# Stacked high/low operands for the score and value products of chunk attention, with a new recombination path for the attention output

A Trainium2 kernel in raw Bass, reviewed for correctness before it was run.

## The reference

~~~python
import jax, jax.numpy as jnp
from jax import lax
import numpy as np
D_MODEL = 1024
BATCH = 1
SEQ = 1024
DEPTH = 2
CHUNK = 64
N_MIXERS = 2
EPS = 1e-6
SGU_BLOCK = 128
GMLP_HIDDEN = 2 * D_MODEL
SGU_GROUPS = 8
SGU_GROUP_DIM = GMLP_HIDDEN // SGU_GROUPS
N_HEADS = 16
HEAD_DIM = D_MODEL // N_HEADS
LEFT_CHUNKS = 8
BAND = (LEFT_CHUNKS + 1) * CHUNK
REL_MIN = -(CHUNK - 1)
REL_MAX = 128
N_REL = REL_MAX - REL_MIN + 1
D_FF = -(-(8 * D_MODEL) // (3 * 256)) * 256
N_A = (DEPTH + 1) // 2
N_B = DEPTH // 2
kernel_name = "hybrid_gmlp_chunkattn_trunk"
def rms_norm(x, g):
    xf = x.astype(jnp.float32)
    y = xf * lax.rsqrt(jnp.mean(xf * xf, axis=-1, keepdims=True) + EPS)
    return (y * g.astype(jnp.float32)).astype(x.dtype)
def gmlp_mixer(h, w_in, v_gain, w_s, b_s, w_out):
    bsz, seq, _ = h.shape
    uv = jax.nn.gelu(h @ w_in)
    u, v = jnp.split(uv, 2, axis=-1)
    v = rms_norm(v, v_gain)
    nb = seq // SGU_BLOCK
    v = v.reshape(bsz, nb, SGU_BLOCK, SGU_GROUPS, SGU_GROUP_DIM)
    pos = jnp.arange(SGU_BLOCK)
    mask = (pos[None, :] // CHUNK) <= (pos[:, None] // CHUNK)
    w = w_s * mask.astype(w_s.dtype)[None]
    v = jnp.einsum('gpq,bnqgc->bnpgc', w, v) + b_s.T[None, None, :, :, None]
    y = u * v.reshape(bsz, seq, GMLP_HIDDEN)
    return y @ w_out
def chunk_attention(h, w_qkv, rel_bias, w_out):
    bsz, seq, _ = h.shape
    nc = seq // CHUNK
    qkv = (h @ w_qkv).reshape(bsz, seq, 3, N_HEADS, HEAD_DIM)
    q, k, v = qkv[:, :, 0], qkv[:, :, 1], qkv[:, :, 2]
    pad = LEFT_CHUNKS * CHUNK
    kp = jnp.pad(k, ((0, 0), (pad, 0), (0, 0), (0, 0)))
    vp = jnp.pad(v, ((0, 0), (pad, 0), (0, 0), (0, 0)))
    qi = jnp.arange(CHUNK)[:, None]
    kj = jnp.arange(BAND)[None, :]
    rel_idx = jnp.clip(qi - (kj - pad), REL_MIN, REL_MAX) - REL_MIN
    bias = rel_bias[:, rel_idx].astype(jnp.float32)
    scale = HEAD_DIM ** -0.5
    def one_chunk(c):
        start = c * CHUNK
        qc = lax.dynamic_slice_in_dim(q, start, CHUNK, axis=1)
        kc = lax.dynamic_slice_in_dim(kp, start, BAND, axis=1)
        vc = lax.dynamic_slice_in_dim(vp, start, BAND, axis=1)
        s = jnp.einsum('bqhd,bkhd->bhqk', qc, kc).astype(jnp.float32) * scale + bias
        valid = kj >= pad - start
        s = jnp.where(valid[None, None], s, -jnp.inf)
        p = jax.nn.softmax(s, axis=-1).astype(vc.dtype)
        return jnp.einsum('bhqk,bkhd->bqhd', p, vc)
    o = lax.map(one_chunk, jnp.arange(nc))
    o = jnp.moveaxis(o, 0, 1).reshape(bsz, seq, N_HEADS * HEAD_DIM)
    return o @ w_out
def swiglu(h, w_gate, w_up, w_down):
    return (jax.nn.silu(h @ w_gate) * (h @ w_up)) @ w_down
def setup_inputs(seed: int = 0) -> dict:
    key = jax.random.key(seed)
    ks = jax.random.split(key, 16)
    f32 = jnp.float32
    def nrm(k, shape, scale):
        return jax.random.normal(k, shape, f32) * scale
    return {
        "x": jax.random.normal(ks[0], (BATCH, SEQ, D_MODEL), f32),
        "norm_mix_g": 1.0 + nrm(ks[1], (DEPTH, D_MODEL), 0.05),
        "norm_ffn_g": 1.0 + nrm(ks[2], (DEPTH, D_MODEL), 0.05),
        "final_g": 1.0 + nrm(ks[3], (D_MODEL,), 0.05),
        "a_w_in": nrm(ks[4], (N_A, D_MODEL, 2 * GMLP_HIDDEN), D_MODEL ** -0.5),
        "a_v_gain": 1.0 + nrm(ks[5], (N_A, GMLP_HIDDEN), 0.05),
        "a_w_s": nrm(ks[6], (N_A, SGU_GROUPS, SGU_BLOCK, SGU_BLOCK), 0.5 * SGU_BLOCK ** -0.5),
        "a_b_s": 1.0 + nrm(ks[7], (N_A, SGU_GROUPS, SGU_BLOCK), 0.1),
        "a_w_out": nrm(ks[8], (N_A, GMLP_HIDDEN, D_MODEL), GMLP_HIDDEN ** -0.5),
        "b_w_qkv": nrm(ks[9], (N_B, D_MODEL, 3 * N_HEADS * HEAD_DIM), D_MODEL ** -0.5),
        "b_rel_bias": nrm(ks[10], (N_B, N_HEADS, N_REL), 0.5),
        "b_w_out": nrm(ks[11], (N_B, N_HEADS * HEAD_DIM, D_MODEL), (N_HEADS * HEAD_DIM) ** -0.5),
        "ffn_w_gate": nrm(ks[12], (DEPTH, D_MODEL, D_FF), D_MODEL ** -0.5),
        "ffn_w_up": nrm(ks[13], (DEPTH, D_MODEL, D_FF), D_MODEL ** -0.5),
        "ffn_w_down": nrm(ks[14], (DEPTH, D_FF, D_MODEL), D_FF ** -0.5),
    }
def reference(x, norm_mix_g, norm_ffn_g, final_g, a_w_in, a_v_gain, a_w_s, a_b_s,
              a_w_out, b_w_qkv, b_rel_bias, b_w_out, ffn_w_gate, ffn_w_up, ffn_w_down):
    for i in range(DEPTH):
        j = i // N_MIXERS
        hn = rms_norm(x, norm_mix_g[i])
        if i % N_MIXERS == 0:
            x = x + gmlp_mixer(hn, a_w_in[j], a_v_gain[j], a_w_s[j], a_b_s[j], a_w_out[j])
        else:
            x = x + chunk_attention(hn, b_w_qkv[j], b_rel_bias[j], b_w_out[j])
        hn = rms_norm(x, norm_ffn_g[i])
        x = x + swiglu(hn, ffn_w_gate[i], ffn_w_up[i], ffn_w_down[i])
    return rms_norm(x, final_g)
_drawn_inputs = setup_inputs
def setup_inputs(seed=0):
    import zlib
    import numpy as np
    out = dict(_drawn_inputs(seed))
    spreads = {}
    factors = {'a_v_gain': 4.039}
    for name, (base, spread) in spreads.items():
        noise = np.random.default_rng([zlib.crc32(name.encode()), seed]).standard_normal(out[name].shape)
        drawn = base * np.exp(spread * noise) if base else spread * noise
        out[name] = __import__('jax').numpy.asarray(drawn.astype(out[name].dtype))
    for name, factor in factors.items():
        out[name] = (out[name] * factor).astype(out[name].dtype)
    return out
~~~

## The kernel before

This version passed the check below.

Parts that the change does not touch are left out, as marked.

~~~python
from contextlib import ExitStack
import concourse.bass as bass
from concourse import mybir
F32 = mybir.dt.float32
F32R = mybir.dt.float32r
ALU = mybir.AluOpType
ACT = mybir.ActivationFunctionType
P = 128
SEQ = 1024
D = 1024
KT = D // P
HALF = SEQ // 2
NH2 = SEQ // HALF
UNIT = 1024
CHUNK = 64
EPS = 1e-6
GMLP = 2 * D
GROUPS = 8
GDIM = GMLP // GROUPS
BLOCKS = SEQ // P
CB = GMLP // 512
HEADS = 16
HD = D // HEADS
PAIRS = HEADS // 2
LEFT = 8 * CHUNK // P
WIN = (LEFT + 1) * P
N_REL = 192
SHIFT = P
SPLIT = 512 - SHIFT
REV = WIN + P - 1
MASKED = -1e30
D_FF = 2816
CHUNKS = D_FF // (2 * P)
Y_DVE = 5
RAW = 2
RING = 6
U_V = CB * 4
U_G = GROUPS * 4
U_F = CHUNKS * 6
U_B = PAIRS * 4
B_V, B_G = 0, U_V
B_F1 = B_G + U_G
B_B = B_F1 + U_F
B_F2 = B_B + U_B
UNITS = B_F2 + U_F
def ge(eng, sem, value):
    if isinstance(value, int) and value <= 0:
        return
# ... lines 49 to 54 left out
def trunk(nc, x_t, gains, v_gain, w_s_t, b_s, rel_rev, ident_d, w_units, out_t):
    v_scratch = nc.dram_tensor("v_scratch", [BLOCKS, P, GMLP], F32).ap()
    rel_scratch_t = nc.dram_tensor("rel_scratch", [HEADS, REV], F32)
    rel_scratch = rel_scratch_t.ap()
    with ExitStack() as ctx:
        def sb(name, shape, dt=F32, at=ctx):
            return at.enter_context(nc.sbuf_tensor(name, shape, dt))
        def sem(name):
            return ctx.enter_context(nc.semaphore(name))
        bank = [ctx.enter_context(nc.psum_tensor(f"bank{i}", [P, 512], F32)) for i in range(4)]
        scores = ctx.enter_context(nc.psum_tensor("scores", [P, 1024], F32))
        probs_t = ctx.enter_context(nc.psum_tensor("probs_t", [P, 1024], F32))
# ... lines 67 to 98 left out
            ws_raw = sb("ws_raw", [P, P], F32, a)
            ws_hi = sb("ws_hi", [P, P], F32R, a)
            ws_lo = sb("ws_lo", [P, P], F32R, a)
            bs = sb("bs", [P, P], F32, a)
        with ExitStack() as f:
            w_hi += [sb(f"w_hi{i}", [P, UNIT], F32R, f) for i in (4, 5)]
            w_lo += [sb(f"w_lo{i}", [P, UNIT], F32R, f) for i in (4, 5)]
            h_hi = sb("h_hi", [P, 2, SEQ], F32R, f)
            h_lo = sb("h_lo", [P, 2, SEQ], F32R, f)
        q_hi = sb("q_hi", [P, SEQ], F32R)
        q_lo = sb("q_lo", [P, SEQ], F32R)
        k_hi = sb("k_hi", [P, SEQ], F32R)
        k_lo = sb("k_lo", [P, SEQ], F32R)
        vz_hi = sb("vz_hi", [P, BLOCKS, 2, P], F32R)
        vz_lo = sb("vz_lo", [P, BLOCKS, 2, P], F32R)
        bias = sb("bias", [P, 2, WIN])
        prob = [sb(f"prob{i}", [P, WIN]) for i in range(2)]
        pt_hi += [sb("pt_hi1", [P, 2 * WIN // P, P], F32R)]
        pt_lo += [sb("pt_lo1", [P, 2 * WIN // P, P], F32R)]
        o_hi = sb("o_hi", [P, HALF], F32R)
        o_lo = sb("o_lo", [P, HALF], F32R)
        rel = v_raw[0][0:HEADS, :, :].rearrange("p t n -> p (t n)")[:, 0:N_REL]
        rel_pad = v_raw[1][0:HEADS, :, :].rearrange("p t n -> p (t n)")[:, 0:REV]
        taken, step_begun = sem("taken"), sem("step_begun")
        small_in = sem("small_in")
        rel_in, rel_padded, rel_out = sem("rel_in"), sem("rel_padded"), sem("rel_out")
        x_in = [[sem(f"x_in{h}_{k}") for k in range(KT)] for h in range(NH2)]
        consts = sem("consts")
        raw_in = [sem(f"raw_in{i}") for i in range(RAW)]
# ... lines 128 to 146 left out
                self.down = sem(name + "_down")
                self.added = sem(name + "_added")
        hid = {"G": Hidden("g"), "F1": Hidden("f1"), "F2": Hidden("f2")}
        p_done, p_read = sem("p_done"), sem("p_read")
        p_hi = sem("p_hi")
        qk_done, biased, neg_done, exp_done = sem("qk_done"), sem("biased"), sem("neg_done"), sem("exp_done")
        inv_done, normed, t_done = sem("inv_done"), sem("normed"), sem("t_done")
        pt_hi_done, pt_lo_done, pv_done = sem("pt_hi_done"), sem("pt_lo_done"), sem("pv_done")
        o_hi_done, o_lo_done = sem("o_hi_done"), sem("o_lo_done")
        bias_in, bias_masked, vz_zero = sem("bias_in"), sem("bias_masked"), sem("vz_zero")
        y_full, y_pool = sem("y_full"), sem("y_pool")
        y_gained = sem("y_gained")
        y_out = sem("y_out")
        def r32(ap):
            return ap.bitcast(F32)
        def toks(h):
            return slice(h * HALF, (h + 1) * HALF)
        NORMS = ["load", "G", "F1", "B", "F2"]
        def x_final(eng, n, h, k):
# ... lines 166 to 168 left out
            elif before == "B":
                eng.wait_ge(p_read, p_number(PAIRS - 1, f"out{h}", k) + 1)
            else:
                its = GROUPS if before == "G" else CHUNKS
# ... lines 173 to 177 left out
        def mean_bank(n, h):
            return bank[4 + h] if NORMS[n] in ("load", "B") else bank[4 * h]
        def out_events(name, lo, hi):
            return [((name, n), n % 2) for n in range(lo, hi)]
        order = {-1: [(("q", 0), 2)]}
# ... lines 183 to 197 left out
        P_BODY = len(order[1])
        def by_pair(table, it, event):
# ... lines 200 to 202 left out
            return it * P_BODY + (table[1, event] - P_BODY)
        def p_number(it, what, i=0):
            return by_pair(number, it, (what, i))
        def p_bank(it, what, i=0):
            return bank_of[it if isinstance(it, int) else 1, (what, i)]
        V_1 = {0: (0, 1, 2), 1: (3, 4, 5, 6), 2: (7,)}
        OUT1P = {3: (0, 1), 4: (2,), 5: (3, 4), 6: (5,), 7: (6, 7)}
        OUT0 = {11: (0,), 12: (1,), 13: (2,), 14: (3,), 15: (4,), 16: (5,), 17: (6,), 18: (7,)}
        NEXT_Q = [{8: (0,), 9: (1, 2), 11: (3, 4), 13: (5, 6), 14: (7,)}, {16: (0,), 17: (1, 2, 3), 18: (4, 5)}]
        def step(s):
            return 2 * (s // 4) + s % 2, s % 4 // 2
        def window(s):
            return max(0, LEFT - step(s)[0]) * P
        def pt_tiles(pt, s):
            return pt[s // 2 % 2][:, s % 2 * (WIN // P) + window(s) // P:(s % 2 + 1) * (WIN // P), :]
        def flipped(ap):
            return ap.rearrange("p (t c) -> p t c", c=P)[:, :, ::-1]
        def tiled(ap):
            return ap.rearrange("p (t c) -> p t c", c=P)
        def in_heads(vz, h, view=lambda ap: ap):
            return view(vz[:, 4 * h:4 * h + 4, :, :]).rearrange("p t a (b c) -> p t (a b) c", c=HD)[:, :, 0::3, :]
        def by_head(ap):
            return ap[:, :].rearrange("p (t a c) -> p t a c", t=4, a=2)
        block = ctx.enter_context(nc.Block())
        @block.sync
        def _(sp):
            def unit(u, r, split):
                ge(sp, w_split, split)
                src = w_units[u] if isinstance(u, int) else w_units[bass.ds(u, 1), :, :].rearrange("u p n -> (u p) n")
                sp.dma_start(raw[r][:, :], src).then_inc(raw_in[r], 16)
            def load_x(h):
                for k in range(KT):
                    sp.dma_start(x[:, k, toks(h)], x_t[k][:, toks(h)]).then_inc(x_in[h][k], 16)
            load_x(0)
            sp.dma_start(gain[:, :, :], gains).then_inc(small_in, 16)
# ... lines 238 to 248 left out
            for k in range(KT):
                sp.wait_ge(y_pool, k + 1)
                sp.dma_start(out_t[k][:, toks(0)], x[:, k, toks(0)]).then_inc(y_out, 16)
            for k in [0, 1, 5, 2, 3, 6, 4, 7]:
                if k < Y_DVE:
                    sp.wait_ge(y_full, k + 1)
                else:
                    sp.wait_ge(y_pool, KT + k - Y_DVE + 1)
                sp.dma_start(out_t[k][:, toks(1)], x[:, k, toks(1)]).then_inc(y_out, 16)
            sp.wait_ge(y_out, 16 * NH2 * KT)
        @block.gpsimd
        def _(pool):
            def split(u, r, loads, slot):
                pool.wait_ge(raw_in[r], loads)
                pool.sem_inc(taken)
                pool.tensor_scalar(w_hi[slot][:, :], raw[r][:, :], 1.0, 1.0, ALU.mult, ALU.mult).then_inc(w_split, 1)
                pool.wait_ge(w_split, u * 2 + 1)
                pool.tensor_tensor(w_lo[slot][:, :], raw[r][:, :], r32(w_hi[slot][:, :]),
                                   ALU.subtract).then_inc(w_split, 1)
            def units(base, count, per, used, peeled=1):
                def one(it):
# ... lines 270 to 282 left out
            def used_g(it, s):
                if isinstance(it, int):
                    pool.wait_ge(v_done, CB * BLOCKS)
                elif s < 2:
                    pool.wait_ge(hid["G"].mm, it * 4 + (s - 1))
                else:
                    pool.wait_ge(hid["G"].down, it * 16)
            def used_f(name):
                def used(it, s):
                    if not isinstance(it, int):
                        if s < 4:
                            pool.wait_ge(hid[name].mm, it * 4 + (s // 2 - 1))
                        else:
                            pool.wait_ge(hid[name].down, it * 16)
# ... lines 297 to 330 left out
        def _(pe):
# ... lines 332 to 370 left out
            def hidden(name, u0, per, it, last, norm, event, hi, lo, hooks):
# ... lines 372 to 383 left out
                def down(h, ahead=0):
                    if name == "G":
                        pe.wait_ge(v_gelu, CB * BLOCKS)
                    if h == 0:
                        pe.wait_ge(w_split, (it * per + (u0 + per - 1)) * 2 + 2)
                    if ahead:
                        pe.wait_ge(s.lo, it * 4 + (2 * h + 1))
                    for n in range(ahead):
                        share(h, n, 0)
                    pe.wait_ge(s.lo, it * 4 + (2 * h + 2))
                    for n in range(KT):
                        for f in range(2 if n >= ahead else 0):
# ... lines 396 to 413 left out
            def gmlp_event(it, h, f, s, hooks):
                def u(f):
                    pe.wait_ge(v_gelu, (CB - 1) * BLOCKS + 2 * f + 2)
                    project([bank[2 * f + 1][:, :]], f, it * 4 + (B_G + f), h, 0, None, hooks)
                start = isinstance(it, int) and it == 0 and h == 0
# ... lines 419 to 433 left out
            def fill(it, what, i=0):
                ge(pe, p_read, by_pair(before, it, (what, i)) + 1)
                return p_bank(it, what, i)
            def part(it, what, h, k, unit, slot):
                if k == 0:
                    fill(it, what, h)
                    pe.wait_ge(w_split, unit * 2 + 2)
                product(p_bank(it, what, h)[:, :], w(slot, k * P, (k + 1) * P), hn(k, toks(h)), k == 0, k == KT - 1,
                        p_done if k == KT - 1 else None)
            def out_product(it, name, n, slot):
                out = fill(it, name, n)
                if name == "out1p":
                    pe.wait_ge(o_lo_done, it * 2)
                product(out[:, :], w(slot, n * P, (n + 1) * P), (o_hi[:, :], o_lo[:, :]), True, True, p_done)
            def scores_of(it, s):
                i, head = step(s)
                rows = slice(head * HD, (head + 1) * HD)
                if s == 0:
                    pe.wait_ge(p_read, p_number(it, "k", 1) + 1)
                ge(pe, biased, it * 16 + s)
                off = window(s)
                tq = slice(i * P, (i + 1) * P)
                parts = ([(off, SPLIT)] if off < SPLIT else []) + [(max(off, SPLIT), WIN)]
                for at, to in parts:
                    tk = slice((i - LEFT) * P + at, (i - LEFT) * P + to)
                    product(scores[:, SHIFT + at:SHIFT + to], (q_hi[rows, tq], q_lo[rows, tq]), (k_hi[rows, tk], k_lo[rows, tk]),
                            True, True, qk_done if to == WIN else None)
            def transpose_probs(it, s):
                i = step(s)[0]
                pe.wait_ge(normed, it * 16 + (s + 1))
                ge(pe, pt_lo_done, it * 16 + s)
                for j in range(max(0, LEFT - i), LEFT + 1):
                    t = pe.transpose(probs_t[:, j * P:(j + 1) * P], prob[s % 2][:, j * P:(j + 1) * P], ident[:, :])
                t.then_inc(t_done, 1)
            def values(it, c):
                i, head = step(2 * c)
                pe.wait_ge(p_read, p_number(it, "vt", (i + 1) // 4) + 1)
                pe.wait_ge(pt_lo_done, it * 16 + (2 * c + 2))
                if c % 4 == 0:
                    ge(pe, o_lo_done, it * 2 + i // 4)
                both = [(key, 0, 2) for key in range(max(0, i - LEFT + 1), i + 1)]
                for key, q, n in both + ([(i - LEFT, 0, 1)] if i >= LEFT else []) + [(i + 1, 1, 1)]:
                    tiles = WIN // P
                    at = q * tiles + key - (i + q - LEFT)
                    cols = slice((i % 4 + q) * P, (i % 4 + q + n) * P)
                    out = bank[3][:, cols]
                    if n == 2:
                        out = tiled(out)
                    parts = [pt[c % 2][:, at:at + tiles:tiles - 1, :] if n == 2 else pt[c % 2][:, at, :]
                             for pt in (pt_hi, pt_lo)]
                    product(out, (vz_hi[:, key, head, :], vz_lo[:, key, head, :]), parts,
                            head == 0 and key == both[0][0] and n == 2, head == 1 and q == 1,
                            pv_done if q == 1 else None)
            def attention(it, first, last):
                u = it * 4 + B_B
                if first:
                    project([fill(-1, "q", 0)[:, :], fill(0, "k", 0)[:, :], fill(0, "v", 0)[:, :]], 0, u, 0, 2,
                            p_done, ((6, lambda: mean(2, 1)),), each=True)
                    project([fill(0, "q first", 1)[:, :], fill(0, "k", 1)[:, :]], 0, u, 1, 2, p_done, each=True)
                else:
                    for what, slot in (("k", 1), ("v", 2)):
                        for h in range(NH2 if what == "k" else 1):
                            for k in range(KT):
                                part(it, what, h, k, u + slot, slot)
                for m in range(19):
# ... lines 499 to 504 left out
                    if m in (1, 3):
                        h = m // 2
                        pe.wait_ge(p_read, p_number(it, "v", h) + 1)
                        out = fill(it, "vt", h)
                        for t in range(4):
                            tr = pe.transpose(out[:, t * P:(t + 1) * P], atmp[h][:, t * P:(t + 1) * P], ident[:, :])
                        tr.then_inc(p_done, 1)
                    for h in range(NH2 if not last else 0):
                        for k in NEXT_Q[h].get(m, ()):
# ... lines 514 to 518 left out
                    for n in OUT0.get(m, ()):
                        if n == 0:
                            pe.wait_ge(w_split, (u + (3 if last else 4)) * 2 + 2)
                            pe.wait_ge(o_lo_done, it * 2 + 1)
                        out_product(it, "out0", n, 3 if last else 0)
                if not last:
                    for k in range(6, KT):
                        part(it, "q", 1, k, u + 3, 3)
                    return
                pe.wait_ge(o_lo_done, it * 2 + 2)
                for n in range(KT):
                    out_product(it, "out1", n, 3)
# ... lines 531 to 543 left out
            repeat(pe, PAIRS, attention)
            pe.wait_ge(p_read, p_number(PAIRS - 1, "out0", 7) + 1)
            def ffn2(it, first, last):
                def hook():
                    mean(3, 1)
                def banks_free():
                    pe.wait_ge(p_read, p_number(PAIRS - 1, "out1", 7) + 1)
                hooks = {0: ((KT - 1, banks_free),), 1: ((2, hook),)} if first else {}
                hidden("F2", B_F2, 6, it, last, 3, ffn_event(B_F2, 3), h_hi, h_lo, hooks)
# ... lines 553 to 555 left out
        def _(act):
# ... lines 557 to 587 left out
            def v_block(it, first, last):
                for t in range(BLOCKS):
# ... lines 590 to 592 left out
                    if not (first and t < 4):
                        act.wait_ge(v_out[r], it * 32 + 16 * (t // 4))
                    act.activation(vst[r][:, :], bank[t][:, :], ACT.Gelu_apprx_tanh).then_inc(v_gelu, 1)
                    act.wait_ge(v_gelu, it * 8 + (t + 1))
                    dst = v_scratch[t][:, it * 512:(it + 1) * 512] if isinstance(it, int) \
# ... lines 598 to 611 left out
            def hi_of_event(s, it, j, dst):
                act.wait_ge(s.full, it * 4 + (j + 1))
                h, f = divmod(j, 2)
                act.activation(dst[:, f, toks(h)], full[f][:, :], ACT.Copy).then_inc(s.hi, 1)
            def gmlp(it, first, last):
                s = hid["G"]
                act.wait_ge(ws_masked, it + 1)
                ge(act, s.mm, it * 4)
                act.activation(ws_hi[:, :], ws_raw[:, :], ACT.Copy).then_inc(ws_hi_done, 1)
                def event(j):
                    h, f = divmod(j, 2)
                    if f == 0:
                        act.wait_ge(v_in[h], (it + 1) * 16)
                        ge(act, s.mm, it * 4 + 2 * h)
                        for t in range(4):
                            act.activation(v_hi[:, t, :], v_raw[h][:, t, :], ACT.Copy,
                                           scale=rv[:, 4 * h + t:4 * h + t + 1]).then_inc(vs_hi, 1)
                    act.wait_ge(s.mm, it * 4 + (j + 1))
                    act.activation(atmp[f][:, :], bank[2 * f + 1][:, :], ACT.Gelu_apprx_tanh).then_inc(s.act, 1)
                    hi_of_event(s, it, j, y_hi)
                for j in range(3):
# ... lines 633 to 642 left out
            def ffn(name, n):
                def one(it, first, last):
                    s = hid[name]
                    def event(j):
                        f = j % 2
                        act.wait_ge(s.mm, it * 4 + (j + 1))
                        act.activation(atmp[f][:, :], bank[2 * f][:, :], ACT.Silu).then_inc(s.act, 1)
                        hi_of_event(s, it, j, h_hi)
                    for j in range(4):
# ... lines 652 to 658 left out
            def load_bias(pair):
                act.dma_start(bias[:, :, :], bass.AP(rel_scratch_t, pair * (2 * REV), [[1, P], [REV, 2], [1, WIN]])
                              ).then_inc(bias_in, 16)
            def p_hi_part(it, what, i, dst, src=None, scale=1.0):
                act.wait_ge(p_done, p_number(it, what, i) + 1)
                act.activation(dst, src if src is not None else p_bank(it, what, i)[:, :], ACT.Copy,
                               scale=scale).then_inc(p_hi, 1)
            def attention(it, first, last):
                def query_hi(it, h, name="q"):
                    p_hi_part(it, name, h, flipped(q_hi[:, toks(h)]), tiled(p_bank(it, name, h)[:, :]), HD ** -0.5)
                if first:
                    load_bias(0)
                    query_hi(-1, 0)
                    p_hi_part(it, "k", 0, k_hi[:, toks(0)])
                    hi_tiles(2, 1)
                    query_hi(0, 1, "q first")
                else:
                    p_hi_part(it, "k", 0, k_hi[:, toks(0)])
                p_hi_part(it, "k", 1, k_hi[:, toks(1)])
                for m in range(19):
                    if 0 <= m - 2 < 16:
                        s = m - 2
                        act.wait_ge(t_done, it * 16 + (s + 1))
                        ge(act, pv_done, it * 8 + (s // 2 - 1))
                        act.activation(pt_tiles(pt_hi, s), tiled(probs_t[:, window(s):WIN]), ACT.Copy
                                       ).then_inc(pt_hi_done, 1)
                    if 0 <= m - 1 < 16:
                        s = m - 1
                        act.wait_ge(inv_done, it * 16 + (s + 1))
                        act.activation(prob[s % 2][:, window(s):], prob[s % 2][:, window(s):], ACT.Copy,
                                       scale=rowinv[:, s % 2:s % 2 + 1]).then_inc(normed, 1)
                    if m < 16:
                        off = window(m)
                        act.wait_ge(neg_done, it * 16 + (m + 1))
                        act.activation(prob[m % 2][:, off:], prob[m % 2][:, off:], ACT.Exp,
                                       bias=negmax[:, m % 2:m % 2 + 1],
                                       accum_out=rowsum[:, m % 2:m % 2 + 1]).then_inc(exp_done, 1)
                    if m in (1, 3):
                        p_hi_part(it, "vt", m // 2, in_heads(vz_hi, m // 2), by_head(p_bank(it, "vt", m // 2)))
                    if m == 15 and not last:
                        load_bias(it + 1)
                    if m in (10, 18):
                        act.wait_ge(pv_done, it * 8 + (4 if m == 10 else 8))
                        if m == 18 or not first:
                            act.wait_ge(p_done, p_number(it, "out0" if m == 18 else "out1p", 7) + 1)
                        act.activation(flipped(o_hi[:, :]), tiled(bank[3][:, :]), ACT.Copy).then_inc(o_hi_done, 1)
                    if m == 14 and not last:
                        query_hi(it, 0)
                    if m >= 12 and last:
                        square(3, 0, m - 12)
                if not last:
                    query_hi(it, 1)
                else:
                    squares(3, 0, 7)
                    std(3, 0)
# ... lines 714 to 723 left out
            act.wait_ge(v_sum, CB)
            act.activation(rv[:, :], ssq[:, :], ACT.Sqrt, bias=eps[:, 0:1], scale=1.0 / GMLP).then_inc(rv_std, 1)
            for r in range(4):
                act.wait_ge(v_out[r], 2 * CB * 16)
# ... lines 728 to 737 left out
        def _(dve):
            def add_squares(n, h, k):
# ... lines 740 to 742 left out
                dve.tensor_tensor(sums(n, h)[:, :], sums(n, h)[:, :], square_buffer(n, h, k)[:, :],
                                  ALU.add).then_inc(acc_done, 1)
            def inverse(n, h, between=lambda: None):
                dve.wait_ge(std_done, NH2 * n + h + 1)
                for piece in range(2):
                    cols = slice(piece * HALF // 2, (piece + 1) * HALF // 2)
                    dve.reciprocal(rstd[h][:, cols], rstd[h][:, cols]).then_inc(rstd_done, 1)
                    if piece == 0:
                        between()
                dve.wait_ge(rstd_done, 2 * (NH2 * n + h) + 2)
            def tile_full(n, h, k):
# ... lines 754 to 756 left out
                dve.scalar_tensor_tensor(full[k % 2][:, :], x[:, k, toks(h)], gain[:, n, k:k + 1], rstd[h][:, :],
                                         ALU.mult, ALU.mult).then_inc(hn_full, 1)
            def tile_lo(n, h, k):
                dve.wait_ge(hn_hi_done, 16 * n + 8 * h + k + 1)
                dve.tensor_tensor(hn_lo[:, k, toks(h)], full[k % 2][:, :], r32(hn_hi[:, k, toks(h)]),
                                  ALU.subtract).then_inc(hn_done, 1)
            def tiles(n, h):
                for k in range(KT + 1):
                    if k < KT:
                        tile_full(n, h, k)
                    if k:
                        tile_lo(n, h, k - 1)
            def sum_squares(n, h, add=lambda k: None):
                for k in range(KT + 1):
                    if k < KT:
# ... lines 772 to 814 left out
            def split_product(s, it, j, lo, hi_part, in1, up):
                h, f = divmod(j, 2)
                ge(dve, s.lo, it * 4 + (j - 1))
                dve.tensor_tensor(full[f][:, :], up, in1, ALU.mult).then_inc(s.full, 1)
                dve.wait_ge(s.hi, it * 4 + (j + 1))
                dve.tensor_tensor(lo[:, f, toks(h)], full[f][:, :], r32(hi_part[:, f, toks(h)]),
                                  ALU.subtract).then_inc(s.lo, 1)
            def adds(s, it):
                def add(h, n):
                    d = 8 * h + n
                    dve.wait_ge(s.down, it * 16 + (d + 1))
                    dve.tensor_tensor(x[:, n, toks(h)], bank[4 + d % 4][:, :], x[:, n, toks(h)],
                                      ALU.add).then_inc(s.added, 1)
                return add
            def all_adds(s, it):
# ... lines 830 to 833 left out
            def gmlp(it, first, last):
# ... lines 835 to 837 left out
                dve.wait_ge(ws_hi_done, it + 1)
                dve.tensor_tensor(ws_lo[:, :], ws_raw[:, :], r32(ws_hi[:, :]), ALU.subtract).then_inc(ws_lo_done, 1)
                def event(j):
                    h, f = divmod(j, 2)
                    if f == 0:
                        for t in range(4):
                            dve.wait_ge(vs_hi, it * 8 + (4 * h + t + 1))
                            dve.scalar_tensor_tensor(v_lo[:, t, :], v_raw[h][:, t, :], rv[:, 4 * h + t:4 * h + t + 1],
                                                     r32(v_hi[:, t, :]), ALU.mult, ALU.subtract).then_inc(vs_lo, 1)
                    dve.wait_ge(s.mm, it * 4 + (j + 1))
                    ge(dve, s.full, it * 4 + j)
                    g_col = vgain[:, 2 * it + f:2 * it + f + 1] if isinstance(it, int) else vgain[:, bass.ds(it * 2 + f, 1)]
                    dve.scalar_tensor_tensor(tiled(mixed[:, :]), tiled(bank[2 * f][:, :]), g_col,
                                             bs[:, None, :].broadcast_to([P, 4, P]), ALU.mult, ALU.add).then_inc(mix_done, 1)
                    dve.wait_ge(mix_done, it * 4 + (j + 1))
                    dve.wait_ge(s.act, it * 4 + (j + 1))
# ... lines 854 to 861 left out
            def ffn(name, n):
                def one(it, first, last):
# ... lines 864 to 868 left out
                    for j in range(3):
                        event(j)
                        if first and j == 0:
                            dve.wait_ge(s.lo, 1)
                            tiles(n - 1, 1)
                            dve.wait_ge(hn_done, 16 * n)
                    if last:
                        last_half(s, it, n, adds(s, it), lambda: event(3))
                        if n == 4:
                            for k in range(Y_DVE):
                                dve.scalar_tensor_tensor(x[:, k, toks(1)], x[:, k, toks(1)], gain[:, 4, k:k + 1],
                                                         rstd[1][:, :], ALU.mult, ALU.mult).then_inc(y_full, 1)
                    else:
                        event(3)
                        all_adds(s, it)
                return one
            def p_lo_part(it, what, i, number, dst, hi_part, src=None):
                src = src if src is not None else p_bank(it, what, i)[:, :]
                dve.wait_ge(p_hi, it * 6 + (2 + number))
                dve.tensor_tensor(dst, src, hi_part, ALU.subtract).then_inc(p_read, 1)
            def query_lo(it, h, name="q", number=None):
                dve.wait_ge(p_hi, it * 6 + (2 + 5 + h) if number is None else number)
                dve.scalar_tensor_tensor(flipped(q_lo[:, toks(h)]), tiled(p_bank(it, name, h)[:, :]), HD ** -0.5,
                                         flipped(r32(q_hi[:, toks(h)])), ALU.mult, ALU.subtract).then_inc(p_read, 1)
            def mask_bias(it):
                dve.wait_ge(bias_in, (it + 1) * 16)
                dve.memset(bias[CHUNK:P, :, WIN - CHUNK:WIN], MASKED).then_inc(bias_masked, 1)
                dve.memset(bias[0:CHUNK, :, 0:CHUNK], MASKED).then_inc(bias_masked, 1)
            def attention(it, first, last):
                def out_add(name, h, n):
                    dve.wait_ge(p_done, p_number(it, name, n) + 1)
                    dve.tensor_tensor(x[:, n, toks(h)], p_bank(it, name, n)[:, :], x[:, n, toks(h)],
                                      ALU.add).then_inc(p_read, 1)
                def v_copy(h):
                    dve.wait_ge(p_done, p_number(it, "v", h) + 1)
                    dve.tensor_copy(atmp[h][:, :], p_bank(it, "v", h)[:, :]).then_inc(p_read, 1)
                def keys_lo(h, number):
                    p_lo_part(it, "k", h, number, k_lo[:, toks(h)], r32(k_hi[:, toks(h)]))
                if first:
                    query_lo(-1, 0, "q", 1)
                    keys_lo(0, 0)
                    v_copy(0)
                    tiles(2, 1)
                    query_lo(0, 1, "q first", 3)
                    keys_lo(1, 2)
                    for part in (vz_hi, vz_lo):
                        for head in range(2):
                            dve.memset(r32(part[:, :, head, (1 - head) * HD:(2 - head) * HD]), 0.0).then_inc(vz_zero, 1)
                    mask_bias(0)
                else:
                    for h in range(NH2):
                        keys_lo(h, 1 + h)
                    v_copy(0)
                for m in range(19):
                    if 0 <= m - 1 < 16:
                        s = m - 1
                        c = slice(s % 2, s % 2 + 1)
                        dve.wait_ge(exp_done, it * 16 + (s + 1))
                        dve.reciprocal(rowinv[:, c], rowsum[:, c]).then_inc(inv_done, 1)
                    if 0 <= m - 2 < 16:
                        s = m - 2
                        dve.wait_ge(pt_hi_done, it * 16 + (s + 1))
                        dve.tensor_tensor(pt_tiles(pt_lo, s), tiled(probs_t[:, window(s):WIN]),
                                          r32(pt_tiles(pt_hi, s)), ALU.subtract).then_inc(pt_lo_done, 1)
                    if m < 16:
                        off = window(m)
                        c = slice(m % 2, m % 2 + 1)
                        dve.wait_ge(qk_done, it * 16 + (m + 1))
                        if m == 0:
                            dve.wait_ge(bias_masked, it * 2 + 2)
                        ge(dve, t_done, it * 16 + (m - 1))
                        dve.sem_inc(step_begun)
                        dve.tensor_tensor_reduce(prob[m % 2][:, off:], scores[:, SHIFT + off:SHIFT + WIN],
                                                 bias[:, step(m)[1], off:], 1.0, -3.0e38, ALU.add, ALU.max,
                                                 rowmax[:, c]).then_inc(biased, 1)
                        dve.wait_ge(biased, it * 16 + (m + 1))
                        dve.tensor_scalar(negmax[:, c], rowmax[:, c], -1.0, None, ALU.mult).then_inc(neg_done, 1)
                    if m >= 14 and last:
                        add_squares(3, 0, m - 13)
                    if m in (2, 3):
                        h = m - 2
                        p_lo_part(it, "vt", h, 3 + h, in_heads(vz_lo, h), in_heads(vz_hi, h, r32),
                                  by_head(p_bank(it, "vt", h)))
                    if m == 2:
                        v_copy(1)
                    if m == 14 and not last:
                        query_lo(it, 0)
                    for n in OUT1P.get(m, ()) if not first else ():
                        out_add("out1p", 1, n)
                    if m in (10, 18):
                        dve.wait_ge(o_hi_done, it * 2 + (1 if m == 10 else 2))
                        dve.tensor_tensor(flipped(o_lo[:, :]), tiled(bank[3][:, :]), flipped(r32(o_hi[:, :])),
                                          ALU.subtract).then_inc(o_lo_done, 1)
                    for n in OUT0.get(m, ()):
                        out_add("out0", 0, n)
                if not last:
                    mask_bias(it + 1)
                    query_lo(it, 1)
                    return
                for k in (6, 7):
                    add_squares(3, 0, k)
# ... lines 970 to 1005 left out
def kernel(x, norm_mix_g, norm_ffn_g, final_g, a_w_in, a_v_gain, a_w_s, a_b_s, a_w_out, b_w_qkv, b_rel_bias,
# ... lines 1007 to 1010 left out
    def tile_of(w, n):
        return w[:, n * P:(n + 1) * P].reshape(KT, P, P).transpose(1, 0, 2).reshape(P, UNIT)
    def rows_of(w, n):
        return w[n * P:(n + 1) * P, :]
    a = [np.asarray(t) for t in (a_w_in, a_w_out, b_w_qkv, b_w_out, ffn_w_gate, ffn_w_up, ffn_w_down)]
# ... lines 1016 to 1046 left out
        "gains": g.reshape(5, KT, P).transpose(2, 0, 1),
        "v_gain": np.asarray(a_v_gain)[0].reshape(GMLP // P, P).T,
        "w_s_t": np.asarray(a_w_s)[0].transpose(0, 2, 1),
        "b_s": np.asarray(a_b_s)[0],
        "rel_rev": np.asarray(b_rel_bias)[0][:, ::-1],
        "ident": np.eye(P, dtype=np.float32),
        "w_units": units,
    }
    arrays = {name: np.ascontiguousarray(t) for name, t in arrays.items()}
    nc = bacc.Bacc("TRN2", target_bir_lowering=False, num_devices=1)
    ins = [nc.dram_tensor(name + "_in", t.shape, F32, kind="ExternalInput").ap() for name, t in arrays.items()]
    out = nc.dram_tensor("out_t", (KT, P, SEQ), F32, kind="ExternalOutput").ap()
    trunk(nc, *ins, out)
    r = run_bass_kernel_spmd(nc, [{name + "_in": t for name, t in arrays.items()}], core_ids=[0])
    return np.ascontiguousarray(r.results[0]["out_t"].reshape(D, SEQ).T).reshape(1, SEQ, D)
~~~

## The change

The three-product float32r split in attention becomes two full-height matmuls. For scores, `q2` stacks a head's high and low query parts on the two partition halves, against `k2_hi` (the high key part in both halves) and `k2_lo` (the low part padded with zeros). For values, `v2` holds the high and low value columns side by side, so one stationary load yields both partial outputs on opposite partition halves. ScalarE moves the low half across partitions into `o_side`, VectorE adds it into `o_full`, and the existing `o_hi`/`o_lo` split then reads `o_full`.

~~~diff
--- before.py
+++ after.py
@@ -104,18 +104,18 @@
             w_hi += [sb(f"w_hi{i}", [P, UNIT], F32R, f) for i in (4, 5)]
             w_lo += [sb(f"w_lo{i}", [P, UNIT], F32R, f) for i in (4, 5)]
             h_hi = sb("h_hi", [P, 2, SEQ], F32R, f)
             h_lo = sb("h_lo", [P, 2, SEQ], F32R, f)
-        q_hi = sb("q_hi", [P, SEQ], F32R)
-        q_lo = sb("q_lo", [P, SEQ], F32R)
-        k_hi = sb("k_hi", [P, SEQ], F32R)
-        k_lo = sb("k_lo", [P, SEQ], F32R)
-        vz_hi = sb("vz_hi", [P, BLOCKS, 2, P], F32R)
-        vz_lo = sb("vz_lo", [P, BLOCKS, 2, P], F32R)
+        q2 = sb("q2", [P, 2, SEQ], F32R)
+        k2_hi = sb("k2_hi", [P, 2, SEQ], F32R)
+        k2_lo = sb("k2_lo", [P, 2, SEQ], F32R)
+        v2 = sb("v2", [P, BLOCKS, 2, P], F32R)
         bias = sb("bias", [P, 2, WIN])
         prob = [sb(f"prob{i}", [P, WIN]) for i in range(2)]
         pt_hi += [sb("pt_hi1", [P, 2 * WIN // P, P], F32R)]
         pt_lo += [sb("pt_lo1", [P, 2 * WIN // P, P], F32R)]
+        o_side = sb("o_side", [P, 2 * P])
+        o_full = sb("o_full", [P, HALF])
         o_hi = sb("o_hi", [P, HALF], F32R)
         o_lo = sb("o_lo", [P, HALF], F32R)
         rel = v_raw[0][0:HEADS, :, :].rearrange("p t n -> p (t n)")[:, 0:N_REL]
         rel_pad = v_raw[1][0:HEADS, :, :].rearrange("p t n -> p (t n)")[:, 0:REV]
@@ -152,9 +152,10 @@
         qk_done, biased, neg_done, exp_done = sem("qk_done"), sem("biased"), sem("neg_done"), sem("exp_done")
         inv_done, normed, t_done = sem("inv_done"), sem("normed"), sem("t_done")
         pt_hi_done, pt_lo_done, pv_done = sem("pt_hi_done"), sem("pt_lo_done"), sem("pv_done")
         o_hi_done, o_lo_done = sem("o_hi_done"), sem("o_lo_done")
-        bias_in, bias_masked, vz_zero = sem("bias_in"), sem("bias_masked"), sem("vz_zero")
+        o_moved, o_added = sem("o_moved"), sem("o_added")
+        bias_in, bias_masked, k2_zero = sem("bias_in"), sem("bias_masked"), sem("k2_zero")
         y_full, y_pool = sem("y_full"), sem("y_pool")
         y_gained = sem("y_gained")
         y_out = sem("y_out")
         def r32(ap):
@@ -218,10 +219,13 @@
         def flipped(ap):
             return ap.rearrange("p (t c) -> p t c", c=P)[:, :, ::-1]
         def tiled(ap):
             return ap.rearrange("p (t c) -> p t c", c=P)
-        def in_heads(vz, h, view=lambda ap: ap):
-            return view(vz[:, 4 * h:4 * h + 4, :, :]).rearrange("p t a (b c) -> p t (a b) c", c=HD)[:, :, 0::3, :]
+        def rows_of(head):
+            return slice(head * HD, (head + 1) * HD)
+        def v2_part(h, lo):
+            quarters = v2[:, 4 * h:4 * h + 4, :, :].rearrange("p t a (b c) -> p t (a b) c", c=HD)
+            return quarters[:, :, 1:3, :] if lo else quarters[:, :, 0::3, :]
         def by_head(ap):
             return ap[:, :].rearrange("p (t a c) -> p t a c", t=4, a=2)
         block = ctx.enter_context(nc.Block())
         @block.sync
@@ -446,19 +450,21 @@
                     pe.wait_ge(o_lo_done, it * 2)
                 product(out[:, :], w(slot, n * P, (n + 1) * P), (o_hi[:, :], o_lo[:, :]), True, True, p_done)
             def scores_of(it, s):
                 i, head = step(s)
-                rows = slice(head * HD, (head + 1) * HD)
                 if s == 0:
                     pe.wait_ge(p_read, p_number(it, "k", 1) + 1)
+                    pe.wait_ge(k2_zero, 2)
                 ge(pe, biased, it * 16 + s)
                 off = window(s)
                 tq = slice(i * P, (i + 1) * P)
                 parts = ([(off, SPLIT)] if off < SPLIT else []) + [(max(off, SPLIT), WIN)]
                 for at, to in parts:
                     tk = slice((i - LEFT) * P + at, (i - LEFT) * P + to)
-                    product(scores[:, SHIFT + at:SHIFT + to], (q_hi[rows, tq], q_lo[rows, tq]), (k_hi[rows, tk], k_lo[rows, tk]),
-                            True, True, qk_done if to == WIN else None)
+                    out = scores[:, SHIFT + at:SHIFT + to]
+                    pe.matmul(out, q2[:, head, tq], k2_hi[:, head, tk], start=True, stop=False)
+                    mm = pe.matmul(out, q2[:, head, tq], k2_lo[:, head, tk], start=False, stop=True)
+                mm.then_inc(qk_done, 1)
             def transpose_probs(it, s):
                 i = step(s)[0]
                 pe.wait_ge(normed, it * 16 + (s + 1))
                 ge(pe, pt_lo_done, it * 16 + s)
@@ -468,23 +474,24 @@
             def values(it, c):
                 i, head = step(2 * c)
                 pe.wait_ge(p_read, p_number(it, "vt", (i + 1) // 4) + 1)
                 pe.wait_ge(pt_lo_done, it * 16 + (2 * c + 2))
-                if c % 4 == 0:
-                    ge(pe, o_lo_done, it * 2 + i // 4)
+                if c % 2 == 0:
+                    ge(pe, o_added, it * 8 + c)
                 both = [(key, 0, 2) for key in range(max(0, i - LEFT + 1), i + 1)]
                 for key, q, n in both + ([(i - LEFT, 0, 1)] if i >= LEFT else []) + [(i + 1, 1, 1)]:
                     tiles = WIN // P
                     at = q * tiles + key - (i + q - LEFT)
-                    cols = slice((i % 4 + q) * P, (i % 4 + q + n) * P)
+                    cols = slice((2 * head + q) * P, (2 * head + q + n) * P)
                     out = bank[3][:, cols]
                     if n == 2:
                         out = tiled(out)
                     parts = [pt[c % 2][:, at:at + tiles:tiles - 1, :] if n == 2 else pt[c % 2][:, at, :]
                              for pt in (pt_hi, pt_lo)]
-                    product(out, (vz_hi[:, key, head, :], vz_lo[:, key, head, :]), parts,
-                            head == 0 and key == both[0][0] and n == 2, head == 1 and q == 1,
-                            pv_done if q == 1 else None)
+                    pe.matmul(out, v2[:, key, head, :], parts[0], start=head == 0 and key == both[0][0] and n == 2, stop=False)
+                    mm = pe.matmul(out, v2[:, key, head, :], parts[1], start=False, stop=head == 1 and q == 1)
+                    if q == 1:
+                        mm.then_inc(pv_done, 1)
             def attention(it, first, last):
                 u = it * 4 + B_B
                 if first:
                     project([fill(-1, "q", 0)[:, :], fill(0, "k", 0)[:, :], fill(0, "v", 0)[:, :]], 0, u, 0, 2,
@@ -664,18 +671,35 @@
                 act.activation(dst, src if src is not None else p_bank(it, what, i)[:, :], ACT.Copy,
                                scale=scale).then_inc(p_hi, 1)
             def attention(it, first, last):
                 def query_hi(it, h, name="q"):
-                    p_hi_part(it, name, h, flipped(q_hi[:, toks(h)]), tiled(p_bank(it, name, h)[:, :]), HD ** -0.5)
+                    act.wait_ge(p_done, p_number(it, name, h) + 1)
+                    for head in range(2):
+                        op = act.activation(flipped(q2[rows_of(head), head, toks(h)]),
+                                            tiled(p_bank(it, name, h)[rows_of(head), :]), ACT.Copy, scale=HD ** -0.5)
+                    op.then_inc(p_hi, 1)
+                def key_hi(h):
+                    act.wait_ge(p_done, p_number(it, "k", h) + 1)
+                    for to in range(2):
+                        for head in range(2):
+                            op = act.activation(k2_hi[rows_of(head if to == 0 else 1 - head), head, toks(h)],
+                                                p_bank(it, "k", h)[rows_of(head), :], ACT.Copy)
+                    op.then_inc(p_hi, 1)
+                def o_move(tiles):
+                    act.wait_ge(pv_done, it * 8 + (2 * tiles + 2))
+                    ge(act, o_added, it * 8 + 2 * tiles)
+                    for head in range(2):
+                        act.activation(o_side[rows_of(head), :], bank[3][rows_of(1 - head), head * 2 * P:(head + 1) * 2 * P],
+                                       ACT.Copy).then_inc(o_moved, 1)
                 if first:
                     load_bias(0)
                     query_hi(-1, 0)
-                    p_hi_part(it, "k", 0, k_hi[:, toks(0)])
+                    key_hi(0)
                     hi_tiles(2, 1)
                     query_hi(0, 1, "q first")
                 else:
-                    p_hi_part(it, "k", 0, k_hi[:, toks(0)])
-                p_hi_part(it, "k", 1, k_hi[:, toks(1)])
+                    key_hi(0)
+                key_hi(1)
                 for m in range(19):
                     if 0 <= m - 2 < 16:
                         s = m - 2
                         act.wait_ge(t_done, it * 16 + (s + 1))
@@ -693,16 +717,18 @@
                         act.activation(prob[m % 2][:, off:], prob[m % 2][:, off:], ACT.Exp,
                                        bias=negmax[:, m % 2:m % 2 + 1],
                                        accum_out=rowsum[:, m % 2:m % 2 + 1]).then_inc(exp_done, 1)
                     if m in (1, 3):
-                        p_hi_part(it, "vt", m // 2, in_heads(vz_hi, m // 2), by_head(p_bank(it, "vt", m // 2)))
+                        p_hi_part(it, "vt", m // 2, v2_part(m // 2, False), by_head(p_bank(it, "vt", m // 2)))
                     if m == 15 and not last:
                         load_bias(it + 1)
+                    if m in (6, 10, 14, 18):
+                        o_move((m - 6) // 4)
                     if m in (10, 18):
-                        act.wait_ge(pv_done, it * 8 + (4 if m == 10 else 8))
+                        act.wait_ge(o_added, it * 8 + (4 if m == 10 else 8))
                         if m == 18 or not first:
                             act.wait_ge(p_done, p_number(it, "out0" if m == 18 else "out1p", 7) + 1)
-                        act.activation(flipped(o_hi[:, :]), tiled(bank[3][:, :]), ACT.Copy).then_inc(o_hi_done, 1)
+                        act.activation(flipped(o_hi[:, :]), tiled(o_full[:, :]), ACT.Copy).then_inc(o_hi_done, 1)
                     if m == 14 and not last:
                         query_hi(it, 0)
                     if m >= 12 and last:
                         square(3, 0, m - 12)
@@ -887,10 +913,13 @@
                 dve.wait_ge(p_hi, it * 6 + (2 + number))
                 dve.tensor_tensor(dst, src, hi_part, ALU.subtract).then_inc(p_read, 1)
             def query_lo(it, h, name="q", number=None):
                 dve.wait_ge(p_hi, it * 6 + (2 + 5 + h) if number is None else number)
-                dve.scalar_tensor_tensor(flipped(q_lo[:, toks(h)]), tiled(p_bank(it, name, h)[:, :]), HD ** -0.5,
-                                         flipped(r32(q_hi[:, toks(h)])), ALU.mult, ALU.subtract).then_inc(p_read, 1)
+                for head in range(2):
+                    op = dve.scalar_tensor_tensor(flipped(q2[rows_of(1 - head), head, toks(h)]),
+                                                  tiled(p_bank(it, name, h)[rows_of(head), :]), HD ** -0.5,
+                                                  flipped(r32(q2[rows_of(head), head, toks(h)])), ALU.mult, ALU.subtract)
+                op.then_inc(p_read, 1)
             def mask_bias(it):
                 dve.wait_ge(bias_in, (it + 1) * 16)
                 dve.memset(bias[CHUNK:P, :, WIN - CHUNK:WIN], MASKED).then_inc(bias_masked, 1)
                 dve.memset(bias[0:CHUNK, :, 0:CHUNK], MASKED).then_inc(bias_masked, 1)
@@ -902,19 +931,31 @@
                 def v_copy(h):
                     dve.wait_ge(p_done, p_number(it, "v", h) + 1)
                     dve.tensor_copy(atmp[h][:, :], p_bank(it, "v", h)[:, :]).then_inc(p_read, 1)
                 def keys_lo(h, number):
-                    p_lo_part(it, "k", h, number, k_lo[:, toks(h)], r32(k_hi[:, toks(h)]))
+                    dve.wait_ge(p_hi, it * 6 + (2 + number))
+                    for head in range(2):
+                        rows = rows_of(head)
+                        op = dve.tensor_tensor(k2_lo[rows, head, toks(h)], p_bank(it, "k", h)[rows, :],
+                                               r32(k2_hi[rows, head, toks(h)]), ALU.subtract)
+                    op.then_inc(p_read, 1)
+                def o_add(tiles):
+                    ge(dve, o_hi_done, it * 2 + tiles // 2)
+                    for head in range(2):
+                        rows = rows_of(head)
+                        dve.wait_ge(o_moved, it * 8 + (2 * tiles + 1 + head))
+                        dve.tensor_tensor(o_full[rows, tiles % 2 * 2 * P:(tiles % 2 + 1) * 2 * P],
+                                          bank[3][rows, head * 2 * P:(head + 1) * 2 * P], o_side[rows, :],
+                                          ALU.add).then_inc(o_added, 1)
                 if first:
                     query_lo(-1, 0, "q", 1)
                     keys_lo(0, 0)
                     v_copy(0)
                     tiles(2, 1)
                     query_lo(0, 1, "q first", 3)
                     keys_lo(1, 2)
-                    for part in (vz_hi, vz_lo):
-                        for head in range(2):
-                            dve.memset(r32(part[:, :, head, (1 - head) * HD:(2 - head) * HD]), 0.0).then_inc(vz_zero, 1)
+                    for head in range(2):
+                        dve.memset(r32(k2_lo[rows_of(1 - head), head, :]), 0.0).then_inc(k2_zero, 1)
                     mask_bias(0)
                 else:
                     for h in range(NH2):
                         keys_lo(h, 1 + h)
@@ -946,19 +987,21 @@
                     if m >= 14 and last:
                         add_squares(3, 0, m - 13)
                     if m in (2, 3):
                         h = m - 2
-                        p_lo_part(it, "vt", h, 3 + h, in_heads(vz_lo, h), in_heads(vz_hi, h, r32),
+                        p_lo_part(it, "vt", h, 3 + h, v2_part(h, True), r32(v2_part(h, False)),
                                   by_head(p_bank(it, "vt", h)))
                     if m == 2:
                         v_copy(1)
                     if m == 14 and not last:
                         query_lo(it, 0)
                     for n in OUT1P.get(m, ()) if not first else ():
                         out_add("out1p", 1, n)
+                    if m in (6, 10, 14, 18):
+                        o_add((m - 6) // 4)
                     if m in (10, 18):
                         dve.wait_ge(o_hi_done, it * 2 + (1 if m == 10 else 2))
-                        dve.tensor_tensor(flipped(o_lo[:, :]), tiled(bank[3][:, :]), flipped(r32(o_hi[:, :])),
+                        dve.tensor_tensor(flipped(o_lo[:, :]), tiled(o_full[:, :]), flipped(r32(o_hi[:, :])),
                                           ALU.subtract).then_inc(o_lo_done, 1)
                     for n in OUT0.get(m, ()):
                         out_add("out0", 0, n)
                 if not last:
@@ -1052,9 +1095,9 @@
         "ident": np.eye(P, dtype=np.float32),
         "w_units": units,
     }
     arrays = {name: np.ascontiguousarray(t) for name, t in arrays.items()}
-    nc = bacc.Bacc("TRN2", target_bir_lowering=False, num_devices=1)
+    nc = bacc.Bacc("TRN2", target_bir_lowering=False, num_devices=1, dynamic_dma_scratch_size=8192)
     ins = [nc.dram_tensor(name + "_in", t.shape, F32, kind="ExternalInput").ap() for name, t in arrays.items()]
     out = nc.dram_tensor("out_t", (KT, P, SEQ), F32, kind="ExternalOutput").ap()
     trunk(nc, *ins, out)
     r = run_bass_kernel_spmd(nc, [{name + "_in": t for name, t in arrays.items()}], core_ids=[0])
~~~

## The check

The check is the build for the chip, then a run in the instruction-level simulator with its race detector on. The run must end, and the outputs must be finite and agree with the reference within bounds. The ways it can end:

A. it passes
B. a data race: two accesses to the same memory (SBUF, PSUM or DRAM) that nothing orders, a PSUM bank conflict among them
C. a semaphore race: a wait that different increments can meet, or an increment or clear that is not ordered with a wait and can change what the wait sees
D. deadlock or hang: instructions wait on each other for ever, whether the build finds the cycle, the simulator stops, or the run times out
E. NaN or inf turns up in an output or on the way
F. wrong values: finite, but they differ from the reference by more than the check allows
G. a read of memory that was never written or still holds another tile's data, or an access out of bounds
H. the build refuses the kernel: no space, an operand or instruction that the hardware rules do not allow, or a check of the builder such as low-precision accumulation
I. the chip stops the program with an error

## The review, before the run

**Score algebra.** `key_hi` writes head h's keys to both halves of `k2_hi[:, h]`. `query_lo` fills the half that `query_hi` leaves. The first matmul therefore gives q_hi·k_hi + q_lo·k_hi, and the second gives q_hi·k_lo. The zero half of `k2_lo` is covered by the memsets, and `pe.wait_ge(k2_zero, 2)` orders them before the first score. `q2`, `k2_hi` and `v2` are fully written before use.

**Value algebra.** `0::3` and `1:3` pick quarters (0,3) and (1,2). Head 0 gets [hi, lo] and head 1 gets [lo, hi], which matches `rows_of` in `o_move` and `o_add`.

**Accumulation in `bank[3]`.** Only head 0's first matmul has `start`, and it clears the whole bank's bits on all four quadrants. Head 1 then overwrites columns 256:512 with its first product and accumulates afterwards. The columns are disjoint, so this is legal.

**Counts.**
- `pv_done` rises 8 per trip, and `o_move` waits for 2, 4, 6, 8.
- `o_moved` and `o_added` each rise 8 per trip.
- `values` waits for `it * 8 + c` at even c, so c=2 needs both adds of tile pair 0.
- `p_hi` still rises 6 per middle trip, and each split `p_read` event still rises once.

**Deadlock.** `o_move(0)` at m=6 needs values c=1, whose `pt_lo_done` comes from VectorE m=5. At m=14 VectorE runs `query_lo` before `o_add(2)`. ScalarE's `o_move(2)` needs `o_added` 4 from m=10 and values c=5, whose `pt_lo_done` comes from VectorE m=13, so no cycle closes. At m=10 and 18 the chain move, add, `o_hi`, `o_lo` runs forward.

**`o_full` and `o_side` reuse.** `o_add` waits for `o_hi_done`. The earlier `o_lo` read is ordered through `o_lo_done`, PE, `p_done` and `out_add`. `o_move` waits for `o_added` before it overwrites `o_side`.

**Aliasing.** The four new tensors are 8 KiB each, the same 32 KiB as before. `q2` lies over `w_hi4/5`, `k2_hi` over `w_lo4/5`, `k2_lo` over `h_hi` and `v2` over `h_lo`. FFN1's PE reads precede the first `p_done`. FFN2's weight slots still lie over data last read by the scores.

**Space.** `o_side` and `o_full` add 3 KiB, and the smaller DMA scratch should give back 8 KiB. The DMAs shown are issued from SP and ACT, so the software descriptor ring matters little.

**Operand rules.** VectorE ops have one PSUM and one SBUF tensor input. The partition shifts are by 64 rows.

**Least trusted: the handoff between `o_move` and `o_add` on `bank[3]`.**
- ScalarE's first move (head 0) reads rows 64:128, columns 0:256, and increments `o_moved`.
- Its second move (head 1) reads `bank[3][rows_of(0), 256:512]`, that is rows 0:64.
- VectorE's first add waits only for `o_moved` ≥ 2·tiles + 1, which is the first move.
- It then reads `bank[3][rows_of(0), 0:256]`, also rows 0:64.

The second move and the first add are therefore unordered. They touch the same 2 KiB bank in quadrants 0 and 1, differing only in columns. Each takes a few hundred nanoseconds and they start close together, so overlap is the expected case, four times per pair.

The Trainium skill's page "PSUM — Partial Sum Buffer" says that two engines on one bank and quadrant collide, reads against reads and disjoint columns included. In the older code shown, ScalarE and VectorE read a shared bank strictly in turn: `p_hi` before `p_read`, `pt_hi_done` before `pt_lo`, `o_hi_done` before `o_lo`. The per-head wait breaks that habit. Waiting for `2 * tiles + 2` before either add would close it.

No line in the change orders this pair. The remaining doubt is whether the race detector counts two reads as a bank conflict.

Chances: A 0.39, B 0.47, C 0.01, D 0.03, E 0.01, F 0.03, G 0.01, H 0.04, I 0.01.

Forecast: B

## The result

The version failed with a data race.

~~~text
PsumBankConflict: PSUM bank conflict (core 0): DVE READ(bank3) and the earlier Activation READ(bank3) both use PSUM bank 3, partitions 0-31, and nothing orders them: the earlier instruction is Activation instruction #458 and engine DVE is only synchronized with Activation instructions through #457. Two engines may not access one 2048-byte PSUM bank within the same 32-partition quadrant at the same time, reads included and whether or not their bytes overlap (here partitions 0-63 on Activation and 0-63 on DVE): the bank is one single-ported RAM per partition and the hardware does not arbitrate. On trn2 the NEFF runs to completion and NRT reports TRAINIUM_NC_ERROR_TYPE_PSUM_COLLISION (NRT_EXEC_COMPLETED_WITH_ERR, code 1004), a colliding read can return corrupted data and a colliding Activation or DVE write is mostly dropped; measured for every pairing of a PE write, an Activation read or write and a DVE read or write in one block, clean across quadrants and across banks. Order the two with a semaphore wait, or put them on different banks. (neuron-cc's scheduler fences such pairs, in a pass concourse does not run; Tile serializes the accesses to each PSUM bank.)
Prior Instruction I-7042 : ACT Activation out=[dt.float32@o_side_set+16384:[[256, 64], [1, 256]]] in=[dt.float32@bank3_set+256:[[512, 64], [1, 256]], 0, 1, 0] func=ActivationFunctionType.Copy  update:S[o_moved]++1
Current Instruction I-8824 : DVE TensorTensor wait:S[o_moved]>=1 out=[dt.float32@o_full_set:[[512, 64], [1, 256]]] in=[dt.float32@bank3_set:[[512, 64], [1, 256]], dt.float32@o_side_set:[[256, 64], [1, 256]]] op=AluOpType.add  update:S[o_added]++1
~~~

## The repair

A later version passed the same check. Against the failing version:

~~~diff
--- before.py
+++ after.py
@@ -934,21 +934,21 @@
                 def keys_lo(h, number):
                     dve.wait_ge(p_hi, it * 6 + (2 + number))
                     for head in range(2):
                         rows = rows_of(head)
                         op = dve.tensor_tensor(k2_lo[rows, head, toks(h)], p_bank(it, "k", h)[rows, :],
                                                r32(k2_hi[rows, head, toks(h)]), ALU.subtract)
                     op.then_inc(p_read, 1)
                 def o_add(tiles):
                     ge(dve, o_hi_done, it * 2 + tiles // 2)
+                    dve.wait_ge(o_moved, it * 8 + (2 * tiles + 2))
                     for head in range(2):
                         rows = rows_of(head)
-                        dve.wait_ge(o_moved, it * 8 + (2 * tiles + 1 + head))
                         dve.tensor_tensor(o_full[rows, tiles % 2 * 2 * P:(tiles % 2 + 1) * 2 * P],
                                           bank[3][rows, head * 2 * P:(head + 1) * 2 * P], o_side[rows, :],
                                           ALU.add).then_inc(o_added, 1)
                 if first:
                     query_lo(-1, 0, "q", 1)
                     keys_lo(0, 0)
                     v_copy(0)
                     tiles(2, 1)
                     query_lo(0, 1, "q first", 3)
~~~

## Why

**The fault.** `o_move` on ScalarE and `o_add` on VectorE both read `bank[3]`, and one pair of those reads is unordered.

`o_move` issues two copies, each ending in `.then_inc(o_moved, 1)`:

- head 0 reads `bank[3][rows_of(1 - head), ...]`, which is partitions 64 to 127, columns 0 to 255;
- head 1 reads partitions 0 to 63, columns 256 to 511.

`o_add` issues two adds:

- head 0 reads `bank[3][rows, ...]`, which is partitions 0 to 63, columns 0 to 255;
- head 1 reads partitions 64 to 127, columns 256 to 511.

In the failing version the wait stands inside the loop over heads: `dve.wait_ge(o_moved, it * 8 + (2 * tiles + 1 + head))`. As a data dependency it is right, since the first add needs only the rows of `o_side` that the first copy wrote. It says nothing about the second copy, which reads the same partitions of the same bank as the first add.

**How the message arises.** The failing wait is `S[o_moved]>=1`. The formula gives 1 for `it` = 0, `tiles` = 0, `head` = 0, so this is the call at m = 6 in the first trip.

The prior instruction writes `o_side` at offset 16384, which is 64 rows of 256 elements, so its output starts at row 64. It reads `bank3_set+256` over 64 partitions. That is the head 1 copy. VectorE is synchronised only through Activation instruction #457, and the copy is #458.

Both instructions use partitions 0 to 63, hence quadrants 0 and 1 of bank 3; the tool names the quadrant of partitions 0-31 and gives 0-63 for each read. Their columns are disjoint, and the rule does not excuse that.

The second add is safe. Its wait is `2 * tiles + 2`, so both copies have finished. The next `o_move` is safe too, because `ge(act, o_added, it * 8 + 2 * tiles)` holds it behind all earlier adds. One pair per call is therefore exposed, in the calls at m = 6, 10 and 18. At m = 14 it is exposed in the last trip alone: in the other trips VectorE runs `query_lo(it, 0)` before `o_add(2)`, and its wait on `p_hi` is met by `query_hi`, which ScalarE issues after both copies.

**The repair.** It puts `dve.wait_ge(o_moved, it * 8 + (2 * tiles + 2))` before the loop. Only ScalarE increments `o_moved`. It cannot run ahead into the next pair, because that pair waits for this pair's adds. Reaching the value therefore means that both copies of this pair are complete, and no ScalarE read of bank 3 can overlap either add.

This cures the conflict: it adds the missing order, and does not hide the access. It closes no cycle, since neither copy waits for an add of its own pair.

The deleted per-head wait became redundant, because its values, `+ 1` and `+ 2`, are both met by the new one. Deleting it without the new line would not have helped. The repair touches nothing else.

**What is not settled.** The result printed is this one conflict, and the failing version's output values are not shown. The repaired version passed, so the check found nothing else in it. What the later start of the first add costs is not shown.

## On a chip

Yes, if the two reads meet in time, which no chip run shown here establishes. The Trainium skill's page "PSUM — Partial Sum Buffer" reports that a ScalarE read and a VectorE read of one bank and quadrant, even at disjoint columns, end the run with status 1004 and mostly return wrong data. Here that would damage the attention output in `o_side` or `o_full`.

## The review in hindsight

The review found the fault and chose the right letter. The deciding step was to set the partitions of the second move beside those of the first add: both are rows 0:64 of `bank[3]`, while the add waits only for the first move. It also named the fix that the repair uses.

Three flaws are real. It left 0.39 on passing because of doubt "whether the race detector counts two reads as a bank conflict". The page it cited counts reads against reads, and the check runs a race detector, so the doubt deserved less weight.

It also wrote that "VectorE ops have one PSUM and one SBUF tensor input". That is not true of the changed `o_lo` subtraction, which now takes `o_full` and `o_hi`, both in SBUF. Both start at partition 0, so no harm follows, but the line was not checked op by op.

It also counted the exposed overlap "four times per pair". In every trip but the last, the `p_hi` wait in `query_lo` at m = 14 already orders the third.

## What to carry to other kernels

When two engines read one PSUM bank, ask for an order between every pair of their instructions that shares a 32-partition quadrant, even where both only read and their columns differ. A semaphore value chosen for the data dependency can be too small for the bank. This shows most easily when one copy is split into several instructions and the consumer waits for them one by one: write down the partitions of each instruction still outstanding at each wait.
